# Two-layer conditioned trunk with feed-forward, RWKV and attention mixing

A Trainium2 kernel in Tile, and a series of changes to it. Each change is traced through the code, then its result is given.

The kernel runs two layers, each with the phases `ffn1`, `mix` and `ffn2`, over 1024 channels and 512 tokens. Large products split each float32 operand into a high and a low F32R part, and `mm3` adds three TensorEngine matmuls into PSUM. In `mix`, the Python generators `products`, `inverse`, `rwkv` and `attention` are interleaved by an estimated clock that their yields advance. PSUM is divided among the tags `mm`, `r0`, `r1` and `x`, with two one-bank slots each. Tile supplies the semaphores, and manual dependencies and `tc.issue_after` pin chosen orders.

## The inputs

The reference program's inputs, by name, type and shape:

~~~text
x: float32 [1, 512, 1024]
c: float32 [1, 1024]
w_ada: float32 [2, 1024, 9216]
b_ada: float32 [2, 9216]
g_ffn1: float32 [2, 1024]
w_ffn1_in: float32 [2, 1024, 5632]
w_ffn1_out: float32 [2, 2816, 1024]
g_mix: float32 [2, 1024]
w_mix_in: float32 [2, 1024, 2560]
w_mix_out: float32 [2, 1024, 1024]
att_q_gain: float32 [2, 64]
att_k_gain: float32 [2, 64]
att_sinks: float32 [2, 8]
rwkv_mu: float32 [2, 1024]
rwkv_w0: float32 [2, 256]
rwkv_w_w2: float32 [2, 64, 256]
rwkv_a0: float32 [2, 256]
rwkv_a_w2: float32 [2, 64, 256]
rwkv_g_w2: float32 [2, 128, 256]
rwkv_k_k: float32 [2, 256]
rwkv_k_a: float32 [2, 256]
rwkv_r_k: float32 [2, 4, 64]
rwkv_gn_w: float32 [2, 256]
rwkv_gn_b: float32 [2, 256]
conv_w: float32 [2, 3, 256]
g_ffn2: float32 [2, 1024]
w_ffn2_in: float32 [2, 1024, 5632]
w_ffn2_out: float32 [2, 2816, 1024]
~~~

## The kernel

This version passes the check below. Parts that the changes do not touch are left out, as marked.

~~~python
import math
from contextlib import nullcontext
import concourse.bass as bass
import concourse.tile as tile
from concourse import mybir
from concourse._compat import with_exitstack
F32 = mybir.dt.float32
F32R = mybir.dt.float32r
I32 = mybir.dt.int32
AF = mybir.ActivationFunctionType
ALU = mybir.AluOpType
AXL = mybir.AxisListType
ORDER = mybir.DependencyInfo(mybir.DependencyClass.NoSync, mybir.DependencyReason.DATA)
SYNC = mybir.DependencyInfo(mybir.DependencyClass.Sync, mybir.DependencyReason.DATA)
P = 128
D = 1024
T = 512
L = 2
KD = D // P
FF = 2816
NF = FF // P
EPS = 1e-6
GN_EPS = 64e-5
NB = T // P
CH = 64
NC = T // CH
HB = math.exp(-0.5) / 2
BASE = 16
PAD = 24
PLAN = """
# ... lines 31 to 38 left out
HALF = {"a": slice(0, KD // 2), "b": slice(KD // 2, KD)}
BANK = ("r0", "r0", "mm", "r1", "r1", "mm")
GROUPS = ((0, 12), (12, 22))
STEP = 0.65
PACE = {"rwkv": 1.1, "att": 1.0, "LT": 1.0}
LOG = False
def _columns(spec):
    cols, n = {}, 0
    for name, w in spec:
        cols[name] = (n, n + w)
        n += w
    return cols, n
PAR, NPAR = _columns((
# ... lines 52 to 55 left out
CON, NCON = _columns((
# ... lines 57 to 60 left out
def trunk_kernel(ctx, tc, ins, out, layers=L, phases=("ffn1", "mix", "ffn2")):
    nc = tc.nc
    PSUM = bass.MemoryType.PSUM
    const = ctx.enter_context(tc.tile_pool(name="const", bufs=1))
    small_ = ctx.enter_context(tc.tile_pool(name="small", bufs=2))
    hp_ = ctx.enter_context(tc.tile_pool(name="hres", bufs=1))
    wp = ctx.enter_context(tc.tile_pool(name="wp", bufs=3))
    hnp = [ctx.enter_context(tc.tile_pool(name=n, bufs=KD)) for n in ("hnp", "hnp2")]
    sp = ctx.enter_context(tc.tile_pool(name="sp", bufs=2))
    ps = ctx.enter_context(tc.tile_pool(name="ps", bufs=4, space=PSUM))
    dram = ctx.enter_context(tc.tile_pool(name="dram", bufs=1, space=bass.MemoryType.DRAM))
    tt, stt, ts = nc.vector.tensor_tensor, nc.vector.scalar_tensor_tensor, nc.vector.tensor_scalar
    act, mm = nc.scalar.activation, nc.tensor.matmul
    def E(name="e", dt=F32):
        return sp.tile([P, T], dt, name=name, tag="e", bufs=4)
    BANKS = ("mm", "r0", "r1", "x")
    turn = [0]
    def psum(shape, name, tag="x"):
        return ps.tile(shape, F32, name=name, tag=tag, bufs=2)
    def psmm(tags=("mm",)):
        turn[0] += 1
        return psum([P, T], "ps_mm", tags[turn[0] % len(tags)])
    def weave(x):
        return x.rearrange("p (b a) -> p a b", b=2)
    def paired(acc):
        return acc.rearrange("p (a b) -> p a b", b=2)
    def inorder(x, parts=1):
        return x.rearrange("p (h b a) -> p h b a", h=parts, b=2) if parts > 1 else x.rearrange("p (b a) -> p b a", b=2)
    class Woven:
        def __init__(self, pt, parts=1):
            self.parts = parts
            how = ("p (h a b) -> p h b a", {"h": parts}) if parts > 1 else ("p (a b) -> p b a", {})
            self.view = pt.rearrange(how[0], b=2, **how[1])
        def like(self, x):
            return inorder(x, self.parts)
        def pieces(self, x):
            return [(self.view, self.like(x))] if self.parts == 1 else [(self.view[:, h], self.like(x)[:, h]) for h in range(self.parts)]
    def mm3(acc, w, k, x, sl, start, stop):
        wH, wL, xH, xL = w[0][:, k], w[1][:, k], weave(x[0][:, sl]), weave(x[1][:, sl])
        acc = paired(acc)
        mm(acc, wH, xH, start=start, stop=False)
        mm(acc, wH, xL, start=False, stop=False)
        latest["large"] = mm(acc, wL, xH, start=False, stop=stop)
    latest = {}
    def queue_behind(name):
        return tc.issue_after(latest[name].ins) if name in latest else nullcontext()
    def split(hi, lo, src, behind=None):
        a, d = behind or (None, None)
        with queue_behind(a):
            latest["cast"] = nc.scalar.copy(hi, src)
        with queue_behind(d):
            return nc.vector.tensor_sub(lo, src, hi.bitcast(F32))
    ALL = slice(0, T)
    HALVES = (slice(0, T // 2), slice(T // 2, T))
    rows = (slice(0, CH), slice(CH, P))
    STRIPS = [slice(a, a + 32) for a in range(0, P, 32)]
    cT = const.tile([P, KD], F32, name="cT")
    nc.sync.dma_start(cT, ins["cT"])
    con = const.tile([P, NCON], F32, name="con")
    nc.sync.dma_start(con[:, :P], ins["con"][:, :P])
    h = []
    for i in range(0, KD, 2):
        t = hp_.tile([P, 2, T], F32, name=f"h{i}")
        nc.sync.dma_start(t, ins["xT"][i // 2])
        h += [t[:, 0], t[:, 1]]
    par = const.tile([P, L, NPAR], F32, name="par")
    nc.sync.dma_start(par, ins["par"])
    const.tile([P, PAD], F32, name="pad")
    cact = const.tile([P, KD], F32, name="cact")
    act(cact, cT, AF.Silu)
    ones_f = sp.tile([P, P], F32, name="ones_f", tag="e", bufs=4)
    nc.vector.memset(ones_f, 1.0)
    ones_r = const.tile([P, P], F32R, name="ones_r")
# ... lines 134 to 137 left out
    for name, v in (("eps", EPS), ("eps64", 64 * EPS), ("gneps", GN_EPS), ("nhb", -HB)):
        t = const.tile([P, 1], F32, name=f"v_{name}")
        nc.vector.memset(t, v)
        vals[name] = t
    def prm(l, name):
        a, b = PAR[name]
        return par[:, l, a:b]
    def cst(name):
        a, b = CON[name]
        return con[:, a:b]
    def rep(name, n):
        a = cst(name)
        return a.unsqueeze(1).to_broadcast([P, n, a.shape[1]])
    def rep2(name, n):
        a = cst(name)
        return a.unsqueeze(1).unsqueeze(1).to_broadcast([P, 2, n, a.shape[1]])
# ... lines 154 to 156 left out
    def ada_dot(out_, w, crep):
        stt(w, w, 1.0, crep, ALU.mult, ALU.mult, accum_out=out_)
    silu_c = dram.tile([P, D], F32, name="silu_c", tag="silu_c")
    def ada_crep(pool):
        c = pool.tile([P, D], F32, name="crep", tag="crep", bufs=1)
        nc.sync.dma_start(c, silu_c)
        return c
    def ada_load(w):
        nc.gpsimd.dma_start(w, ins["wadaT"][todo[0]])
        return w, todo.pop(0)
    def ada_sums(cols, crep, behind=None):
        with tc.issue_after(behind.ins) if behind else nullcontext():
            for m, (w, (l, i, k)) in enumerate(cols):
                if (l, i) not in mod:
                    mod[l, i] = const.tile([P, KD], F32, name=f"mod{l}_{i}")
# ... lines 172 to 176 left out
    def ada_steps(pool, crep, n, behind=None):
        cols = []
        for _ in todo[:n]:
            ada_turn[0] += 1
            cols.append(ada_load(pool.tile([P, D], F32, name="wada", tag=("first", "third", "sum1")[ada_turn[0] % 3], bufs=1)))
        ada_sums(cols, crep, behind)
    def ada_until(pool, crep, l, i):
        while todo and todo[0] <= (l, i, KD - 1):
            ada_steps(pool, crep, 1)
    def new_ss():
        return sp.tile([P, T], F32, name="ss", tag="ss")
# ... lines 188 to 195 left out
    def square(i, sl):
        sq = E("sq")[:, sl]
        latest["act"] = act(sq, h[i][:, sl], AF.Square)
        return sq
    def norm(l, g, ish, isc, ss):
        hn = [tuple(hnp[k // 4].tile([P, T], F32R, name=n, tag="hn") for n in ("hnH", "hnL")) for k in range(KD)]
        gm = small_.tile([P, KD], F32, name="gmod", tag="gmod")
        rstd = {}
        def scale(ks=slice(0, KD)):
            stt(gm[:, ks], mod[l, isc][:, ks], 1.0, prm(l, g)[:, ks], ALU.add, ALU.mult)
        def stats(sl, sqs):
# ... lines 207 to 217 left out
        def spread(sl):
            r, pt = rstd[sl.start], psum([P, T // 2], "ps_rstd", "r0" if sl.start else "x")
            for b in range(2):
                mm(pt[:, b * P : (b + 1) * P], r[:, b : b + 1].to_broadcast([P, P]), cst("ident"), start=True, stop=True, is_transpose=True)
            rstd[sl.start] = pt
        def apply(sl, ks=range(KD)):
            for i in ks:
                a, b, sh = hn[i][0][:, sl], hn[i][1][:, sl], mod[l, ish][:, i : i + 1]
                t = E("hn_t")[:, : T // 2]
                stt(t, h[i][:, sl], gm[:, i : i + 1], rstd[sl.start], ALU.mult, ALU.mult)
                latest["act"] = latest["norm_act"] = act(a, t, AF.Identity, bias=sh)
                latest["dve"] = latest["norm_dve"] = stt(b, t, sh, a.bitcast(F32), ALU.add, ALU.subtract)
        return hn, scale, stats, spread, apply
    loads = []
    def load_w(src, n=KD, raw=None, pair=None, behind=None, landed=None):
        w = landed or raw or wp.tile([P, KD, P], F32, name="wraw", tag="wraw", bufs=2)
        wH, wL = pair or (wp.tile([P, KD, P], F32R, name=x, tag=x, bufs=4) for x in ("wH", "wL"))
        if landed is None:
            loads.append(nc.sync.dma_start(w[:, :n], src))
        latest["w"] = split(wH[:, :n], wL[:, :n], w[:, :n], behind)
        return wH, wL
    def projector(srcs, hn, tags, pts=None, ahead=0, ready=(), first=("mm", "mm", "r1")):
        ws = list(ready) if pts is None else [None] * len(pts) + list(ready)
        def fetch(n):
            places = {3: ("norm_act", "norm_dve"), 4: ("act", "dve")} if ready and pts is None else {}
            ws.extend(load_w(s, behind=places.get(len(ws))) for s in srcs[len(ws) : n])
        if pts is None:
            fetch(3)
            pts = [psum([P, T], "ps_mm", tag) for tag in first]
            for sl in HALVES:
                for k in range(KD):
                    for w, pt in zip(ws, pts):
                        mm3(pt[:, sl], w, k, hn[k], sl, k == 0 and sl is HALVES[0], k == KD - 1 and sl is HALVES[1])
                    yield
            whole = [Woven(pt, 2) for pt in pts]
        else:
            whole = [Woven(pt) for pt in pts]
        n0 = len(pts)
        fetch(n0 + ahead)
        yield from whole
        for n in range(n0, len(srcs)):
            fetch(n + 1 + ahead)
            w = ws[n]
            pt = psmm(tags)
            for k in range(KD):
                mm3(pt, w, k, hn[k], ALL, k == 0, k == KD - 1)
                yield
            yield Woven(pt)
    def residual(pt, i, gate, ss, sl=ALL):
        hs = inorder(h[i][:, sl])
        done = stt(hs, Woven(pt).view, gate[:, i : i + 1], hs, ALU.mult, ALU.add)
        add_ss(ss, i, sl)
        return done
    def last_residual(pt, i, gate, ss, sl):
        residual(pt, i, gate, None, sl)
        return None if ss is None else square(i, sl)
    def ffn(l, w_in, w_pair, w_out, hn, im, ss, need, then, first, ready, coming):
        H2 = T // 2
        lo_, hi_ = HALVES
        with tc.tile_pool(name="act", bufs=1) as ap_:
            com = {n: tuple(ap_.tile([P, 4, H2], F32R, name=x, tag="com", bufs=8) for x in ("comH", "comL")) for n in ("P1", "P2", "T3", "T4")}
            n_first = 2 if first is None else 4
            tiles = (t for t in projector([w_in[l, j, g] for j in range(2 * n_first) for g in range(2)], hn, BANKS[:3], first, 1, ready) if t is not None)
            xs, Xs, waiting, done, after, second = {}, {}, [], [None], [None], [None]
            def flush():
                for f in waiting:
                    done[0] = f()
                waiting.clear()
            def hl(w, add_to=None):
                pair = tuple(wp.tile([P, KD, P], F32R, name=x, tag=x, bufs=4) for x in ("wH", "wL"))
                parted = split(*pair, w)
                if add_to is not None:
                    with tc.issue_after(parted.ins):
                        tt(add_to, add_to, w, ALU.add)
                return pair
            def raw(src, tag=None):
                w = (ap_.tile if tag else wp.tile)([P, KD, P], F32, name=tag or "wraw", tag=tag or "wraw", bufs=1 if tag else 2)
                with tc.issue_after(after[0].ins) if after[0] else nullcontext():
                    nc.sync.dma_start(w, src)
                return w
            def plus(w, src):
                nc.gpsimd.dma_start(w, src, accum_op=ALU.add)
            def new_x(p):
                X = tuple(ap_.tile([P, 2, T], F32R, name=x, tag="act", bufs=12) for x in ("actH", "actL"))
                Xs[p] = X
                for i in range(2):
                    xs[2 * p + i] = tuple(x[:, i] for x in X)
                return X
            rows_, sums = [], {}
            def whole(n):
                for k in (2 * n, 2 * n + 4):
                    x = ap_.tile([P, 2, T], F32, name="x", tag="act", bufs=12)
                    for i in range(2):
                        tt(x[:, i], *(t.bitcast(F32) for t in hn[k + i]), ALU.add)
                    rows_.append(x)
            def combine(name):
# ... lines 314 to 316 left out
                q = sums["P2"] if name == "T4" else ap_.tile([P, 4, H2], F32, name="q", tag=tags[name], bufs=1)
# ... lines 318 to 340 left out
            def put(X, sl, x):
                nc.scalar.copy(X[0][:, :, sl], x)
                return tt(X[1][:, :, sl], x, X[0][:, :, sl].bitcast(F32), ALU.subtract)
            def pair_in(p):
                A = lambda g, kh: w_pair[l, p, g, kh]
# ... lines 346 to 349 left out
                X = new_x(p)
                half_ = lambda n: E(n).rearrange("p (i t) -> p i t", i=2)
                S = raw(A(1, 0), ("sum0", "sum1")[p % 2])
# ... lines 353 to 382 left out
                def rest():
                    prod(pD, hl(raw(A(1, 1))), T4, False)
                    tt(flat(gate), vD, flat(gate), ALU.mult)
                    return put(X, lo_, gate)
                waiting.append(rest)
            full = lambda X, n, sl: X[n][:, :, sl].bitcast(F32)
            qs = {}
            def gathered(p, j0):
                b = j0 // 2
                if p == b + 1:
                    qs["P1"] = ap_.tile([P, 4, H2], F32, name="q", tag="crep", bufs=1)
                elif p == b + 2:
                    qs["P2"], qs["T3"] = (ap_.tile([P, 4, H2], F32, name="q", tag="act", bufs=12) for _ in range(2))
# ... lines 396 to 410 left out
            def parted_to(name, q):
                new = tuple(ap_.tile([P, 4, H2], F32R, name=x, tag="com", bufs=8) for x in ("comH", "comL"))
                split(*new, q)
                made[name] = [tuple(t[:, k] for t in new) for k in range(4)]
            def strassen_out(j0, j1):
                kc = j0 + 8
                def last_part():
                    q = qs["P2"]
                    for n in range(2):
                        y, x2 = q[:, 2 * n : 2 * n + 2], Xs[j0 // 2 + 2 + n]
                        stt(y, y, -1.0, full(x2, 0, lo_), ALU.mult, ALU.subtract)
                        tt(y, y, full(x2, 1, lo_), ALU.subtract)
                    parted_to("T4", q)
                B11, B21, B22 = ([tuple(t[:, sl] for t in xs[k0 + k]) for k in range(4)] for k0, sl in ((j0, lo_), (j0 + 4, lo_), (j0 + 4, hi_)))
                ncg = small_.tile([P, KD], F32, name="ncg", tag="gmod")
                ts(ncg, cg, -1.0, None, ALU.mult)
                flat = lambda t: t.rearrange("p i (b a) -> p i b a", b=2)
                half_ = lambda n: E(n).rearrange("p (i t) -> p i t", i=2)
                def parts(u, g, kh):
                    return [(slice(4 * e, 4 * e + 4), w_out[l, 4 * u + 2 * g + e, :, j0 + 4 * kh : j0 + 4 * kh + 4]) for e in range(2)]
                def raw_(srcs, tag=None):
                    w = (ap_.tile if tag else wp.tile)([P, KD, P], F32, name=tag or "wraw", tag=tag or "wraw", bufs=1 if tag else 2)
                    for c, s in srcs:
                        nc.sync.dma_start(w[:, c], s)
                    return w
                def add_(w, srcs):
                    for c, s in srcs:
                        nc.gpsimd.dma_start(w[:, c], s, accum_op=ALU.add)
                def rows_to(i0, gate, sl, x, woven=False):
                    for i in range(2):
                        hs = h[i0 + i][:, sl]
                        if woven:
                            hs = inorder(hs)
                        stt(hs, x[:, i], gate[:, i0 + i : i0 + i + 1], hs, ALU.mult, ALU.add)
# ... lines 445 to 452 left out
                for u in range(2):
# ... lines 454 to 460 left out
                    S = raw_(parts(u, 1, 0), ("sum0", "sum1")[u])
# ... lines 462 to 492 left out
            def pieces(i, g, j0, j1):
                n = (j1 - j0) // 2
                for k0 in (j0, j0 + n):
                    turn_[0] += 1
                    w = None
                    if g and (turn_[0] - 2 * KD - 1) % 6 > 1:
                        w = ap_.tile([P, KD, P], F32, name="wraw", tag="com", bufs=8)
                    elif not g and i < 7 and turn_[0] % 3 == 0:
                        w = ap_.tile([P, KD, P], F32, name="wraw", tag="sum0", bufs=1)
# ... lines 502 to 505 left out
            def beside(m):
                for m_, n in when:
                    if m_ == m:
                        with queue_behind("w" if n_first == 2 and m else None):
                            (combine if type(n) is str else whole)(n)
            crep = ada_crep(ap_) if n_first == 4 else None
            for g, (j0, j1) in enumerate(GROUPS):
                for p in range(j0 // 2, j1 // 2):
                    if p < n_first:
                        X = new_x(p)
                        for j in (2 * p, 2 * p + 1):
# ... lines 517 to 521 left out
                            if n_first == 4 and j < 3:
                                tc.add_manual_dep(casts[j].ins, gated.ins.name, ORDER, reason="the first gates stand before further weights")
# ... lines 524 to 545 left out
                if g == 0:
                    cg = small_.tile([P, KD], F32, name="cg", tag="cg")
# ... lines 548 to 567 left out
            for i in (6, 7):
                for j in (j0, j0 + n):
                    pair = tuple(ap_.tile([P, KD, P], F32R, name=x, tag="com", bufs=8) for x in ("wH", "wL"))
                    last[i, j] = load_w(w_out[l, i, :, j : j + n], n, None, pair)
            raws, nxt = [], []
            for w, t in zip(coming, ("first", "third", "sum1")):
                raws.append(ap_.tile([P, KD, P], F32, name="wraw", tag=t, bufs=1))
                loads.append(nc.sync.dma_start(raws[-1], w))
            def next_weights(n):
                for w in raws[len(nxt) : n]:
                    nxt.append(tuple(wp.tile([P, KD, P], F32R, name=x, tag=x, bufs=4) for x in ("wH", "wL")))
                    split(*nxt[-1], w, ("act", "dve"))
            def third_weights(parts):
                if not parts:
                    parts.extend(wp.tile([P, KD, P], F32R, name=x, tag=x, bufs=4) for x in ("wH", "wL"))
# ... lines 583 to 616 left out
    def mix(l, hn, ss, mp, then, ready):
        wi, wo1, wo2 = ins["wmi"], ins["wmo1"], ins["wmo2"]
        def small(name, w, bufs=2):
            return mp.tile([P, w], F32, name=name, tag=name, bufs=bufs)
        def pair(name):
            pool = hnp[name in ("y4", "y5", "yr")]
            return tuple(pool.tile([P, T], F32R, name=name + n, tag="hn") for n in "HL")
        def S(q, name, shape=(P, T)):
            return mp.tile(list(shape), F32, name=f"{name}{q}", tag=f"s{q}", bufs=8)
        def U(q, name, shape):
            return mp.tile(shape, F32, name=f"{name}{q}", tag=f"u{q}", bufs=4)
        def EQ(q, name):
            return mp.tile([P, T], F32, name=name, tag=f"e{q}", bufs=2)
        def EA(name):
            return mp.tile([P, T], F32, name=name, tag="ea", bufs=3)
        def A(name):
            return mp.tile([P, T], F32, name=name, tag="att", bufs=2)
        def headsum(src, name, tag="x"):
            pt = psum([P, T], name, tag)
            mm(pt, cst("bones"), src, start=True, stop=True)
            return pt
        chunks = lambda t: t.rearrange("p (c t) -> p c t", t=CH)
        blocks = lambda t: t.rearrange("p (b c) -> p b c", c=P)
        lw = mp.tile([P, 2 * P], F32, name="lw", tag="lw")
        nc.sync.dma_start(lw, ins["lora"][l])
        mu, cwp = prm(l, "mu"), prm(l, "cw")
        cm = small_.tile([P, KD], F32, name="cm", tag="cg")
# ... lines 644 to 647 left out
        def shifted(pt, j, z):
            act(pt.like(z), pt.view, AF.Copy, scale=got["om"][:, j : j + 1])
            w = T // (2 * pt.parts)
            for b in range(2 * pt.parts):
                later = z[:, b * w + 1 : min(b * w + w + 1, T)]
                seen = pt.view[:, b] if pt.parts == 1 else pt.view[:, b // 2, b % 2]
                stt(later, seen[:, : later.shape[1]], mu[:, j : j + 1], later, ALU.mult, ALU.add)
            return z
        lead = [None]
        def pe(*args, **kw):
            m = mm(*args, **kw)
            if lead[0] is not None:
                tc.add_manual_dep(m.ins, lead[0].ins.name, ORDER, reason="a step stands behind the large products before it")
                lead[0] = None
            return m
        def turn_(pt, x):
            for b in range(NB):
                pe(pt[:, b], x[:, b * P : (b + 1) * P], cst("ident"), start=True, stop=True, is_transpose=True)
        def roots(srcs, name, bias, scale, low=None):
            n = len(srcs)
            pt = psum([P, n, NB, 2], name)
            for i, x in enumerate(srcs):
                for b in range(NB):
                    for s in STRIPS:
                        pe(pt[s, i, b], x[:, b * P : (b + 1) * P][:, s], cst("bones2")[:, :2], start=True, stop=True)
            r = small(name, n * NB * 2).rearrange("p (n b g) -> p n b g", n=n, g=2)
            if low is not None:
                ts(r, pt, low, None, ALU.max)
                act(r, r, AF.Sqrt)
            else:
                act(r, pt, AF.Sqrt, bias=bias, scale=scale)
            nc.vector.reciprocal(r, r)
            wide = U(0, "wide", [P, n, NB, 2, CH])
            for i in range(n):
                nc.scalar.copy(wide[:, i], r[:, i].unsqueeze(3).to_broadcast([P, NB, 2, CH]))
            return wide
        def spread_heads(r, pts):
            for i, pt in enumerate(pts):
                for b in range(NB):
                    pe(pt[:, b * P : (b + 1) * P], r[:, i, b].rearrange("p g z -> p (g z)"), cst("ident"), start=True, stop=True, is_transpose=True)
            return pts
        def products():
            tiles = projector([wi[l, n] for n in range(20)], hn, ("mm",), ahead=1, ready=ready, first=("mm", "r1", "r1"))
            def tile_():
                pt = None
                while pt is None:
                    pt = next(tiles)
                    if pt is None:
                        yield
                return pt
            def large():
                lead[0] = latest["large"]
            pt = yield from tile_()
            om, w0h, a0h, gqk, omka = (small(n, w, 1) for n, w in (("om", 8), ("w0h", 2), ("a0h", 2), ("gqk", 1), ("omka", 2)))
            ts(omka, prm(l, "ka"), -1.0, 1.0, ALU.mult, ALU.add)
            ts(om, mu, -1.0, 1.0, ALU.mult, ALU.add)
            ts(w0h, prm(l, "w0"), 0.5, None, ALU.mult)
# ... lines 705 to 712 left out
            pt = yield from tile_()
            kt = A("kt")
            nc.scalar.copy(pt.like(kt), pt.view)
            ksq = EA("ksq")
            act(ksq, kt, AF.Square)
            pt = yield from tile_()
            vr = EA("vr")
            nc.scalar.copy(pt.like(vr), pt.view)
            yield
            yield
            yield
            large()
            pv = psum([P, NB, P], "ps_vt")
            turn_(pv, vr)
            V = blocks(A("V"))
            nc.scalar.copy(V, pv)
            qr = mp.tile([P, 4, T], F32, name="qr", tag="qr")
# ... lines 730 to 732 left out
            for i in range(4):
                pt = yield from tile_()
                copied = nc.scalar.copy(pt.like(qr[:, i]), pt.view)
                if i == 0:
                    latest["act"] = copied
                if i == 0:
                    large()
                    rk = roots([ksq], "rk", vals["eps"], 1.0 / CH)
                if i == 1:
                    large()
                    (pk,) = spread_heads(rk, [psum([P, T], "ps_ks")])
                    stt(kt, kt, gqk, pk, ALU.mult, ALU.mult)
                if i % 2 == 0:
                    sqs += (lambda t: [t[:, 0], t[:, 1]])(U(1, "qsq", [P, 2, T]))
                act(pt.like(sqs[i]), pt.view, AF.Square)
            for _ in range(5):
                yield
            large()
            pq = psum([P, T], "ps_q")
            for i in (3, 2, 1, 0):
                pe(pq[32 * i : 32 * i + 32], cst("bones2"), sqs[i], start=True, stop=True)
            root = sqs[0]
            act(root, pq, AF.Sqrt, bias=vals["eps64"])
# ... lines 756 to 770 left out
            gd = shifted((yield from tile_()), 7, mp.tile([P, T], F32, name="gd", tag="gd"))
# ... lines 772 to 775 left out
            for q in range(2):
# ... lines 777 to 782 left out
                cv = mp.tile([P, T], F32, name="conv_y", tag="cv", bufs=1) if q == 0 else EA("conv_y")
# ... lines 784 to 804 left out
            for i in range(KD - 2):
# ... lines 806 to 812 left out
                if i == 0:
                    assert "o" in done
                    cols = []
                    crep = mp.tile([P, 2, D], F32, name="crep", tag="qr")[:, 0]
# ... lines 817 to 829 left out
        def inverse():
            LT = got["LT"]
            NM = CH // BASE
            square = lambda t: t[:, : BASE * BASE].rearrange("p (t u) -> p t u", u=BASE)
            G, V_ = square(EQ(0, "G")), square(EQ(1, "inv"))
            NE, PM = 2 * NB, BASE * (CH + 1)
            PE_ = 2 * NM * PM
            dl = dram.tile([2 * NE * PE_], F32, name="dl", tag="dl", bufs=2)
# ... lines 838 to 847 left out
            for s in range(BASE - 1):
                n = BASE - 1 - s
                t = mp.tile([P, BASE * BASE // 4], F32, name="elim", tag="elim", bufs=2)[:, : n * (s + 1)].rearrange("p (t u) -> p t u", u=s + 1)
# ... lines 851 to 854 left out
            C = EQ(0, "C").rearrange("p (q n u) -> p q n u", q=4, u=BASE)
            di = dram.tile([2 * NE, 2 * NM * BASE, BASE], F32, name="di", tag="di", bufs=2)
            nc.gpsimd.dma_start(di.rearrange("n (m t) u -> (n m) t u", t=BASE), V_)
            nc.gpsimd.dma_start(C[:, :2].rearrange("p q n u -> p (q n) u"), di.rearrange("n p u -> p n u"))
            C_ = [C[:, q] for q in range(2)]
            yield 0, 12.5
            T_, TT = ([S(q, n, (P, 2, NB, CH)) for q in range(2)] for n in ("T", "TT"))
# ... lines 862 to 869 left out
        def rwkv():
            lo, omka = got["lo"], got["omka"]
            cw = [slice(q * P, (q + 1) * P) for q in range(2)]
            R = ("r0", "r1")
            at = [prm(l, n) for n in ("kk", "ka", "rk", "gnw", "gnb")]
            kp, kap, rkp, gnw, gnb = ([p[:, q : q + 1] for q in range(2)] for p in at)
            turn = [0]
            def both():
                turn[0] ^= 1
                return (0, 1) if turn[0] else (1, 0)
            def banks(name):
                return [psum([P, T], name, R[q]) for q in range(2)]
            def sums(src, name, qs, tags=R):
                pt = [psum([P, T], name, t) for t in tags]
                for q in qs:
                    pe(pt[q], cst("bones"), src[q], start=True, stop=True)
                return pt
# ... lines 887 to 914 left out
            AR = [U(q, "AR", [P, 2, NC, CH]) for q in range(2)]
# ... lines 916 to 927 left out
            B_, K_ = ([U(q, n, [P, 2, NB, 2, CH]) for q in range(2)] for n in "BK")
            both_masks = con[:, CON["su"][0] : CON["iu"][1]]
            def pairs(src, to, a0, a1):
                n, qs = a1 - a0, both()
                pts = [[psum([P, NB, n * CH], "ps_c", R[q]) for _ in range(2)] for q in range(2)]
# ... lines 933 to 943 left out
            def quarters(name, n=1, w=CH):
                return [[psum([P, n, NB, w], name, R[q]) for _ in range(2)] for q in range(2)]
            def gathered(pts, j):
                return [(slice(0, P), 0, pts[0][:, j])] + [(rows[c], 1, pts[1][rows[1 - c], j]) for c in range(2)]
            def invert():
                T_, TT = got["T"], got["TT"]
                X = [S(q, "X", (P, 2, NB, CH)) for q in range(2)]
                def each(q, pts, j, lhs, rhs):
                    for b, e, c in corners:
                        pe(pts[q][e][rows[c ^ e], j, b], lhs[q][rows[c], e, b], rhs[q][rows[c], e, b], start=True, stop=True)
                for lev in range(2):
# ... lines 955 to 961 left out
                    for later in held if lev else ():
                        tc.add_manual_dep(later.ins, new.ins.name, ORDER, reason="the inverse goes first")
# ... lines 964 to 970 left out
                    for q in qs:
                        for j, to in ((1, T_), (0, TT))[lev:]:
                            for r, e, x in gathered(pts[q], j):
                                new = tt(to[q][r, e], to[q][r, e], x, ALU.subtract)
                                if lev == 0 and j == 0 and q == qs[1]:
                                    turns.append(new)
                        yield (2.4 - 1.0 * lev if q == qs[0] else 0), 2.8 - 1.2 * lev
            pairs(be, B_, 0, 1)
            LT = [B[:, :, :, 0] for B in B_]
            got["LT"] = LT
            done.add("LT")
            yield 1.4, 1.2
            for q in range(2):
                tt(k_[q], t[q], k_[q], ALU.mult)
                tt(ka[q], k_[q], iP[q], ALU.mult)
            yield 0, 3.2
            AX = [U(q, "AX", [P, 2, NB, 2, CH]) for q in range(2)]
            vN, beN, kaN = ([blocks(S(q, n)) for q in range(2)] for n in ("vN", "beN", "kaN"))
            qs = both()
            pv, pt = banks("ps_beN"), banks("ps_ta")
            for q in qs:
                turn_(blocks(pv[q]), be[q])
                turn_(blocks(pt[q]), AR[q][:, 0].rearrange("p c t -> p (c t)"))
            for q in qs:
                nc.scalar.copy(beN[q], blocks(pv[q]))
                for e in range(2):
                    nc.scalar.copy(AX[q][:, e, :, 0], blocks(pt[q])[:, :, rows[e]])
            yield 1.8, 3.4
            while "r" not in done:
                yield 0, STEP
            bo = [S(q, "bonus") for q in range(2)]
            for q in range(2):
                tt(AR[q][:, 1], chunks(r_[q]), chunks(Pt[q]), ALU.mult)
                stt(bo[q], r_[q], rkp[q], k_[q], ALU.mult, ALU.mult)
            yield 0, 4.2
            pairs(ka, K_, 0, 2)
            yield 2.6, 4.2
            pairs(be, B_, 1, 2)
            yield 1.4, 2.6
            inv = invert()
            while "v" not in done:
                yield next(inv) if "T" in done else (0, STEP)
            qs = both()
            pb = sums(bo, "ps_bo", qs)
            for q in qs:
                tt(bo[q], pb[q], v_[q], ALU.mult)
            yield 1.8, 2.2
            qs = both()
            pv, pt = banks("ps_vN"), banks("ps_kaN")
            for q in qs:
                for b in range(NB):
                    pe(blocks(pv[q])[:, b], v_[q][:, b * P : (b + 1) * P], cst("cen"), start=True, stop=True)
                turn_(blocks(pt[q]), ka[q])
            for q in qs:
                nc.scalar.copy(vN[q], blocks(pv[q]))
                nc.scalar.copy(kaN[q], blocks(pt[q]))
            yield 2.6, 3.2
            qs = both()
            pts = quarters("ps_xv")
            for q in qs:
                for b, e, c in corners:
                    pe(pts[q][e][rows[c ^ e], 0, b], K_[q][rows[c], e, b, 0], vN[q][rows[c], b, rows[e]], start=True, stop=True)
            for q in qs:
                for r, e, x in gathered(pts[q], 0):
                    nc.scalar.copy(AX[q][r, e, :, 1], x)
            yield 1.4, 3.0
            while "T" not in done:
                yield 0, STEP
            yield from inv
            TT = got["TT"]
            Wn = [t.rearrange("p e b a t -> p e b (a t)") for t in AX]
            qs = both()
            pts = quarters("ps_w2", 1, P)
            for q in qs:
# ... lines 1045 to 1051 left out
            GT, N, RT = ([chunks(S(q, n)) for q in range(2)] for n in ("GT", "N", "RT"))
# ... lines 1053 to 1106 left out
            gw = mp.tile([P, 2 * P], F32, name="gw", tag="lw")
# ... lines 1108 to 1124 left out
        def attention():
            kt, V, qr, rq = got["kt"], got["V"], got["qr"], got["rq"]
            snk = prm(l, "sinks").rearrange("p (i g) -> p g i", g=2)
            def scores(b):
                qs = slice(b * P, (b + 1) * P)
                both = [mp.tile([P, 4, P], F32, name="Sc", tag="Sc", bufs=2) for _ in range(2)]
                if b == 0:
                    for Sc in both:
                        nc.gpsimd.memset(Sc, -1e30)
                for i0 in (0, 2):
                    pts = [psum([P, 2, 2, P], "ps_sc") for _ in range(2)]
                    for i in range(2):
                        for g, pt in enumerate(pts):
                            if b:
                                m = pe(pt[:, i].rearrange("p a c -> p (a c)"), qr[rows[g], i0 + i, qs], kt[rows[g], (b - 1) * P : (b + 1) * P], start=True, stop=True)
                            else:
                                m = pe(pt[:, i, 1], qr[rows[g], i0 + i, qs], kt[rows[g], qs], start=True, stop=True)
                            together(m, free[0], SYNC)
                    for Sc, pt in zip(both, pts):
                        if b:
                            nc.scalar.copy(Sc[:, i0 : i0 + 2], pt[:, :, 0])
                        free[0] = nc.vector.copy_predicated(Sc[:, i0 : i0 + 2], rep("mq", 2).bitcast(I32), pt[:, :, 1])
                    if i0 == 0:
                        yield 1.06, 1.8
                return both
            def softmax(b, g, Sc):
                rqb = rq.rearrange("p (b i g) -> p b g i", i=4, g=2)[:, b, g]
                mx = small("mx", 4)
                nc.vector.tensor_reduce(mx, Sc, AXL.X, ALU.max)
                tt(mx, mx, rqb, ALU.mult)
                tt(mx, mx, snk[:, g], ALU.max)
                ts(mx, mx, -1.0, None, ALU.mult)
                es = small("es", 4)
                tt(es, snk[:, g], mx, ALU.add)
                act(es, es, AF.Exp)
                den = small("den", 4)
                for i in range(4):
                    act(Sc[:, i], Sc[:, i], AF.Exp, bias=mx[:, i : i + 1], scale=rqb[:, i : i + 1], accum_out=den[:, i : i + 1])
                return den, es
            made, free = [None], [None]
            def together(m, other, kind=ORDER):
                if other is not None:
                    tc.add_manual_dep(m.ins, other.ins.name, kind, reason="both groups run together")
            def turned(b, Sc):
                pt = psum([P, 4, P], "ps_pt")
                for i in range(4):
                    pe(pt[:, i], Sc[:, i], cst("ident"), start=True, stop=True, is_transpose=True)
                both = []
                for name, src in (("mc", b), ("mp", b - 1))[: 1 + (b > 0)]:
                    t = E("p" + name)
                    made[0] = tt(t.rearrange("p (i q) -> p i q", q=P), pt, rep(name, 4), ALU.mult)
                    if b == 2:
                        held.append(made[0])
                    both.append((t, src))
                return both
            for b in range(NB):
                qs = slice(b * P, (b + 1) * P)
                pm = []
                both = yield from scores(b)
                dens = [softmax(b, g, Sc) for g, Sc in enumerate(both)]
                for g, (Sc, (den, es)) in enumerate(zip(both, dens)):
                    yield 1.06 * (g == 0), 6.4 if g == 0 else 1.2
                    tt(den, den, es, ALU.add)
                    nc.vector.reciprocal(den, den)
                    share = tt(Sc, Sc, den.unsqueeze(2).to_broadcast([P, 4, P]), ALU.mult)
                    for later in turns if (b, g) == (2, 0) else ():
                        tc.add_manual_dep(later.ins, share.ins.name, ORDER, reason="shares go first")
                    yield 0, 1.4
                    pm.append(turned(b, Sc))
                yield 0.4, 3.0
                po = psum([P, 4, P], "ps_av")
                for n in range(len(pm[0])):
                    for g in range(2):
                        t, src = pm[g][n]
                        m = pe(po[rows[g]].rearrange("p i q -> p (i q)"), V[:, src, rows[g]], t, start=n == 0, stop=n == len(pm[0]) - 1)
                        together(m, made[0])
                free[0] = nc.scalar.copy(qr[:, :, qs], po)
                yield 1.9, 1.0
            done.add("ya")
        prod = products()
        live, ready_, waiting = {}, {}, {"rwkv": rwkv, "att": attention, "LT": inverse}
        clock, more, stuck = 0.0, True, False
        while more or live:
            for n in [n for n in waiting if n in done]:
                live[n], ready_[n] = waiting.pop(n)(), clock
            n = min(live, key=ready_.get, default=None)
            if n and (ready_[n] <= clock or stuck or not more):
                clock = max(clock, ready_[n])
                lead[0] = latest["large"]
                step = next(live[n], None)
                if step is None:
# ... lines 1216 to 1262 left out
    def normed(n, ss):
        l, p = seq[n]
        g, im = what[p]
        return norm(l, g, im, im + 1, ss)
    def begin(pool):
        hn = [tuple(hnp[k // 4].tile([P, T], F32R, name=n, tag="hn") for n in ("hnH", "hnL")) for k in range(KD)]
        g1 = prm(0, "g1")
        bsh, bsc = (prm(0, "b_ada")[:, i * KD : (i + 1) * KD] for i in range(2))
        col = {n: pool.tile([P, KD], F32, name=n, tag=n) for n in ("gb", "sc", "sh", "gm0", "sh0")}
        behind = {}
        def pin(e, m):
            if e in behind:
                tc.add_manual_dep(m.ins, behind[e].ins.name, ORDER, reason="the opening keeps its order")
            behind[e] = m
            return m
        wa, wf = {}, {}
        def fetch(token):
            n = int(token[1])
            if token[0] == "a":
                w = wa[n] = pool.tile([P, 2 * D], F32, name="wada", tag="wada", bufs=4)
                pin("SP", nc.sync.dma_start(w, ins["wa0"][n]))
            else:
                if n not in wf:
                    wf[n] = pool.tile([P, KD, P], F32, name="wfirst", tag="wfirst", bufs=6)
# ... lines 1287 to 1289 left out
        def warm(n):
            for _ in range(n):
                pin("PE", mm(pw.rearrange("p (a b) -> p a b", b=P), ones_r, wide, start=True, stop=True))
        cz = pool.tile([P, KD, CH // 2], F32, name="cz", tag="cz")
# ... lines 1294 to 1296 left out
        crep = pool.tile([P, D], F32, name="crep", tag="crep")
# ... lines 1298 to 1303 left out
        for i in range(KD):
            sqs[i] = pool.tile([P, T], F32, name="sqs", tag="z", bufs=KD)
# ... lines 1306 to 1319 left out
        r = pool.tile([P, P], F32, name="rstd_t", tag="rstd_t")
# ... lines 1321 to 1325 left out
        def finish(c, sc, sh):
            pin("ACT", act(col["gm0"][:, c], sc, AF.Identity, bias=col["gb"][:, c], scale=g1[:, c]))
            pin("ACT", act(col["sh0"][:, c], sh, AF.Identity, bias=bsh[:, c]))
        def dot(k, name, half):
            w = wa[k][:, half : half + D]
            pin("DVE", stt(w, w, 1.0, crep, ALU.mult, ALU.mult, accum_out=col[name][:, k : k + 1]))
        more = {"ada0": "a4 w5b", "ada1": "a5 w4b w1b w2b", "e2": "a6 w3b w0b", "e3": "a7"}
        def step(token):
# ... lines 1334 to 1345 left out
            if kind in ("wH", "wL"):
                n, part_ = int(k[0]), HALF[k[1]]
                if n not in ws:
                    home, bufs = (wp, 4) if n < 4 else (pool, 2)
                    ws[n] = tuple(home.tile([P, KD, P], F32R, name=x, tag=x, bufs=bufs) for x in ("wH", "wL"))
# ... lines 1351 to 1361 left out
            if kind == "z":
                zs[k] = pool.tile([P, T], F32, name="z", tag="z", bufs=KD)
# ... lines 1364 to 1375 left out
            elif kind == "part":
                part[k] = pool.tile([P, 2 * P], F32, name="part", tag="part", bufs=2)
# ... lines 1378 to 1399 left out
        for _ in range(2):
            cols.append((pool.tile([P, 2 * D], F32, name="wada", tag="wada", bufs=4)[:, :D], todo[0]))
            pin("SP", nc.sync.dma_start(cols[-1][0], ins["wadaT"][todo.pop(0)]))
        landed = [pool.tile([P, KD, P], F32, name="wfirst", tag="wfirst", bufs=6) for _ in range(2)]
# ... lines 1404 to 1407 left out
        tc.add_manual_dep(kept.ins, behind["DVE"].ins.name, SYNC, reason="after the opening's loads")
# ... lines 1409 to 1412 left out
    with tc.tile_pool(name="first", bufs=1) as fp:
        hn, first, ready, casts = begin(fp)
    for n, (l, p) in enumerate(seq):
# ... lines 1416 to 1422 left out
        def then():
            if nss is None:
                return [lambda *_: None] * 3
            nhn, scale, *steps = normed(n + 1, nss)
            nxt.append(nhn)
            scale()
            return steps
        if p == "mix":
            with tc.tile_pool(name="mix", bufs=1) as mp:
# ... lines 1432 to 1471 left out
    def cols(v, n):
        return v.reshape(L, n, P).transpose(2, 0, 1)
    def twice(v):
        return np.concatenate([v, v], axis=1).T[:, :, None]
# ... lines 1476 to 1485 left out
    def lower(k, u, v):
        return (u >> (k + 1) == v >> (k + 1)) & ((u >> k) & 1 == 1) & ((v >> k) & 1 == 0)
# ... lines 1488 to 1492 left out
def kernel(**inputs):
# ... lines 1494 to 1498 left out
    ins = {k[3:]: nc.dram_tensor(k, v.shape, mybir.dt.from_np(v.dtype), kind="ExternalInput").ap() for k, v in arrays.items()}
    out = nc.dram_tensor("out", (KD, P, T), F32, kind="ExternalOutput").ap()
# ... lines 1501 to 1505 left out
~~~

## The check

Each version is built for the chip and then run in the instruction-level simulator with its race detector on. The run must end, and the outputs must be finite and agree with the reference within bounds. A version can fail by a data race (a PSUM bank conflict among them), a semaphore race, a deadlock, NaN or inf, wrong values, a read of memory that it has not written, or a refusal by the build. The simulator fills memory that was never written with NaN and refuses most reads of bytes that still belong to an earlier tile. Tile gives a tile its slot at its first write; tiles of one tag take their slots in the order in which the code first writes them, while other ready work may be reordered; a deadlock over slots is found when the kernel is built.

## Change 1, to the kernel above

~~~diff
--- before.py
+++ after.py
@@ -663,6 +663,18 @@
         def turn_(pt, x):
             for b in range(NB):
                 pe(pt[:, b], x[:, b * P : (b + 1) * P], cst("ident"), start=True, stop=True, is_transpose=True)
+        def crossed(pts, src, rhs, parts=rows, **kw):
+            for b in range(NB):
+                for s in range(2):
+                    for c in parts:
+                        for q in range(2):
+                            r = rows[s ^ q]
+                            pe(pts[q][c, b, r], src(q, b)[r, c], rhs[r, r], start=True, stop=True, **kw)
+        def turn_both(pts, src):
+            crossed([blocks(pt) for pt in pts], src, cst("ident"), (slice(0, P),), is_transpose=True)
+            return pts
+        def blocks_of(xs):
+            return lambda q, b: xs[q][:, b * P : (b + 1) * P]
         def roots(srcs, name, bias, scale, low=None):
             n = len(srcs)
             pt = psum([P, n, NB, 2], name)
@@ -682,9 +694,12 @@
                 nc.scalar.copy(wide[:, i], r[:, i].unsqueeze(3).to_broadcast([P, NB, 2, CH]))
             return wide
         def spread_heads(r, pts):
+            heads = lambda i, b: r[:, i, b].rearrange("p g z -> p (g z)")
+            if len(pts) == 2:
+                return turn_both(pts, heads)
             for i, pt in enumerate(pts):
                 for b in range(NB):
-                    pe(pt[:, b * P : (b + 1) * P], r[:, i, b].rearrange("p g z -> p (g z)"), cst("ident"), start=True, stop=True, is_transpose=True)
+                    pe(pt[:, b * P : (b + 1) * P], heads(i, b), cst("ident"), start=True, stop=True, is_transpose=True)
             return pts
         def products():
             tiles = projector([wi[l, n] for n in range(20)], hn, ("mm",), ahead=1, ready=ready, first=("mm", "r1", "r1"))
@@ -988,9 +1003,8 @@
             vN, beN, kaN = ([blocks(S(q, n)) for q in range(2)] for n in ("vN", "beN", "kaN"))
             qs = both()
             pv, pt = banks("ps_beN"), banks("ps_ta")
-            for q in qs:
-                turn_(blocks(pv[q]), be[q])
-                turn_(blocks(pt[q]), AR[q][:, 0].rearrange("p c t -> p (c t)"))
+            turn_both(pv, blocks_of(be))
+            turn_both(pt, blocks_of([x[:, 0].rearrange("p c t -> p (c t)") for x in AR]))
             for q in qs:
                 nc.scalar.copy(beN[q], blocks(pv[q]))
                 for e in range(2):
@@ -1017,10 +1031,8 @@
             yield 1.8, 2.2
             qs = both()
             pv, pt = banks("ps_vN"), banks("ps_kaN")
-            for q in qs:
-                for b in range(NB):
-                    pe(blocks(pv[q])[:, b], v_[q][:, b * P : (b + 1) * P], cst("cen"), start=True, stop=True)
-                turn_(blocks(pt[q]), ka[q])
+            crossed([blocks(x) for x in pv], blocks_of(v_), cst("cen"))
+            turn_both(pt, blocks_of(ka))
             for q in qs:
                 nc.scalar.copy(vN[q], blocks(pv[q]))
                 nc.scalar.copy(kaN[q], blocks(pt[q]))
~~~

The change splits the paired transposes in `spread_heads` and `rwkv`, and the `cen` product, into 64-row pieces that alternate between the two `q` tiles. Two things are to be checked: whether matmuls on different row groups never write one PSUM bank at the same time, and whether the pieces of `crossed` add up to the full product, with `cst("cen")` zero outside its diagonal blocks.

With two tiles, `spread_heads` now returns `turn_both(pts, heads)`, where `parts` is the one slice of 128 partitions. For `b` = 0 the loops issue, in this order: `rows[0]` into `pts[0]` columns 0-63, `rows[1]` into `pts[1]` columns 64-127, `rows[1]` into `pts[0]` columns 64-127, `rows[0]` into `pts[1]` columns 0-63. `blocks` gives each tile 4 x 128 fp32 columns, which is 2 KiB, one bank.

The first and third matmuls therefore come from row tiles at partitions 0 and 64, and both write all four quadrants of the bank of `pts[0]`. Between them stands one matmul into the other bank. The Trainium skill's PSUM page states that different row tiles may not write one bank at once and that software must synchronize them. PE issue order lets them overlap, so they collide.

For `cst("cen")`, each piece contracts 64 rows into the same 64 columns, so the sum is complete exactly when both off-diagonal blocks are zero. That condition cannot remove the race on the tiles of `spread_heads`.

Verdict: it fails with a data race.

Result: the version failed with a data race.

~~~text
PsumBankConflict: PSUM bank conflict (core 0): PE WRITE(ps_kk_4099) and the earlier PE WRITE(ps_kk_4099) both use PSUM bank 3, partitions 0-31, and nothing orders them: the earlier instruction is PE instruction #2513 and engine PE is only synchronized with PE instructions through #2496. PSUM collision: two Tensor Engine matmuls from different row tiles (stationary operands at SBUF partitions 0 and 64, tiling mode 64x128) write the same PSUM bank quadrant (partitions 0-127 and 0-127) without ordering. The PE array runs different row tiles of one tiling mode concurrently; on trn2 this is NRT error 1004 (PSUM_COLLISION) at 4 or more fp32 columns per matmul and silently wrong sums at 1-2 columns. Order the two with a semaphore wait, or put them on different banks. (neuron-cc's scheduler fences such pairs, in a pass concourse does not run; Tile serializes the accesses to each PSUM bank.)
[cut]
~~~

## Change 2, to the kernel above

~~~diff
--- before.py
+++ after.py
@@ -1134,12 +1134,13 @@
                 for i0 in (0, 2):
                     pts = [psum([P, 2, 2, P], "ps_sc") for _ in range(2)]
                     for i in range(2):
-                        for g, pt in enumerate(pts):
-                            if b:
-                                m = pe(pt[:, i].rearrange("p a c -> p (a c)"), qr[rows[g], i0 + i, qs], kt[rows[g], (b - 1) * P : (b + 1) * P], start=True, stop=True)
-                            else:
-                                m = pe(pt[:, i, 1], qr[rows[g], i0 + i, qs], kt[rows[g], qs], start=True, stop=True)
-                            together(m, free[0], SYNC)
+                        for c, r in enumerate(rows):
+                            keys = slice(c * CH if b else P, (c + 3) * CH)
+                            for g, pt in enumerate(pts):
+                                to = pt[r, i].rearrange("p a c -> p (a c)")[:, keys]
+                                at = (b - 1) * P
+                                m = pe(to, qr[rows[g], i0 + i, qs][:, r], kt[rows[g], at + keys.start : at + keys.stop], start=True, stop=True)
+                                together(m, free[0], SYNC)
                     for Sc, pt in zip(both, pts):
                         if b:
                             nc.scalar.copy(Sc[:, i0 : i0 + 2], pt[:, :, 0])
~~~

The change splits each score product in `scores` into two 64-query halves, each against only 192 of the 256 keys, or fewer in block 0. Two things are to be checked: whether every element of `pt` read by `nc.scalar.copy` and `copy_predicated` has been written for that tile, and whether each half's `keys` slice covers all scores that the `mq` selection keeps.

`keys = slice(c * CH if b else P, (c + 3) * CH)` gives, in block 0, columns 128-191 for the lower 64 queries and 128-255 for the upper 64. In later blocks it gives 0-191 and 64-255. The reads keep their full shape: `copy_predicated` takes `pt[:, :, 1]`, all 128 partitions and columns 128-255. So in block 0, partitions 0-63 of columns 192-255 are read with no matmul having written them. From block 1 on, `nc.scalar.copy` of `pt[:, :, 0]` also reads partitions 64-127 of columns 0-63 unwritten.

A `ps_sc` tile fills one bank and takes one of the two slots of tag `x`. `pq = psum([P, T], "ps_q")` shares that tag, and its four strips cover all 128 partitions and 512 columns. The skipped words still belong to that earlier tile, and the simulator refuses the read.

As to `mq`, it selects what reaches `Sc` and leaves the operand `pt[:, :, 1]` whole. If it is zero at the lower half's missing keys and set at the upper half's, a chip would discard the stale words unharmed; the read itself is what breaks the check.

Verdict: it reads memory that it has not written, or goes out of bounds.

Result: the version read memory that it had not written, or went out of bounds.

~~~text
RuntimeError: Attempt to read data for psum tensor ps_sc_4415 (id: 99) accessed memory that's potentially conflicting with
  - ps_q_4387 (line 79, id: 96)
~~~

## Change 3, to the kernel above

~~~diff
--- before.py
+++ after.py
@@ -663,6 +663,18 @@
         def turn_(pt, x):
             for b in range(NB):
                 pe(pt[:, b], x[:, b * P : (b + 1) * P], cst("ident"), start=True, stop=True, is_transpose=True)
+        def crossed(pts, src, rhs, parts=rows, **kw):
+            for b in range(NB):
+                for s in range(2):
+                    for c in parts:
+                        for q in range(2):
+                            r = rows[s ^ q]
+                            pe(pts[q][c, b, r], src(q, b)[r, c], rhs[r, r], start=True, stop=True, **kw)
+        def turn_both(pts, src):
+            crossed([blocks(pt) for pt in pts], src, cst("ident"), (slice(0, P),), is_transpose=True)
+            return pts
+        def blocks_of(xs):
+            return lambda q, b: xs[q][:, b * P : (b + 1) * P]
         def roots(srcs, name, bias, scale, low=None):
             n = len(srcs)
             pt = psum([P, n, NB, 2], name)
@@ -988,9 +1000,8 @@
             vN, beN, kaN = ([blocks(S(q, n)) for q in range(2)] for n in ("vN", "beN", "kaN"))
             qs = both()
             pv, pt = banks("ps_beN"), banks("ps_ta")
-            for q in qs:
-                turn_(blocks(pv[q]), be[q])
-                turn_(blocks(pt[q]), AR[q][:, 0].rearrange("p c t -> p (c t)"))
+            turn_both(pv, blocks_of(be))
+            turn_both(pt, blocks_of([x[:, 0].rearrange("p c t -> p (c t)") for x in AR]))
             for q in qs:
                 nc.scalar.copy(beN[q], blocks(pv[q]))
                 for e in range(2):
~~~

The change replaces the full-height transposes of `be` and of the first half of `AR` with 64-row transposes that alternate between the two `q` tiles. Two things are to be checked: whether matmuls on different row groups never write the same bank of `pv` or `pt` at the same time, and whether `crossed` fills every block in the layout the copies to `beN` and `AX` expect.

`banks("ps_beN")` makes two tiles of 512 fp32 columns, 2 KiB or one bank each, under `r0` and `r1`. `turn_both(pv, blocks_of(be))` walks `b`, `s`, then `q` with `r = rows[s ^ q]`. For `b` = 0 the first matmul takes `be[0]` rows 0-63 into `pv[0]` columns 0-63. The second takes `be[1]` rows 64-127 into `pv[1]`. The third takes `be[0]` rows 64-127 into `pv[0]` columns 64-127.

The first and third use row tiles at partitions 0 and 64 and write all 128 partitions of one bank, with only a matmul for the other bank between them. The Trainium skill's PSUM page guards PSUM by bank and quadrant, not by address, so disjoint columns do not help: two row tiles of one tiling mode writing one bank and quadrant raise a collision unless software orders them. Nothing but PE issue order separates this pair, so the writes to `ps_beN` race.

The layout itself is right. Over `s`, each `q` and `b` receives both halves `r`, so `blocks(pv[q])` and `blocks(pt[q])[:, :, rows[e]]` would hold the old transposes. The collision precedes those copies.

Verdict: it fails with a data race.

Result: the version failed with a data race.

~~~text
PsumBankConflict: PSUM bank conflict (core 0): PE WRITE(ps_beN_4329) and the earlier PE WRITE(ps_beN_4329) both use PSUM bank 2, partitions 0-31, and nothing orders them: the earlier instruction is PE instruction #2648 and engine PE is only synchronized with PE instructions through #2619. PSUM collision: two Tensor Engine matmuls from different row tiles (stationary operands at SBUF partitions 0 and 64, tiling mode 64x128) write the same PSUM bank quadrant (partitions 0-127 and 0-127) without ordering. The PE array runs different row tiles of one tiling mode concurrently; on trn2 this is NRT error 1004 (PSUM_COLLISION) at 4 or more fp32 columns per matmul and silently wrong sums at 1-2 columns. Order the two with a semaphore wait, or put them on different banks. (neuron-cc's scheduler fences such pairs, in a pass concourse does not run; Tile serializes the accesses to each PSUM bank.)
[cut]
~~~

## Change 4, to the kernel above

This one passes the check and is taken as given; a later change starts from it.

~~~diff
--- before.py
+++ after.py
@@ -663,6 +663,18 @@
         def turn_(pt, x):
             for b in range(NB):
                 pe(pt[:, b], x[:, b * P : (b + 1) * P], cst("ident"), start=True, stop=True, is_transpose=True)
+        heads = lambda pt: pt.rearrange("p (q b z) -> p q b z", q=2, z=CH)
+        def by_heads(pts, xs, rhs, parts=rows, **kw):
+            for b in range(NB):
+                for q in range(2):
+                    for c in parts:
+                        for e, r in enumerate(rows):
+                            pe(heads(pts[e])[c, q, b], xs[q][r, b * P : (b + 1) * P][:, c], rhs[r, r], start=True, stop=True, **kw)
+        def turn_heads(pts, xs):
+            by_heads(pts, xs, cst("ident"), (slice(0, P),), is_transpose=True)
+        def join(to, pts, q):
+            for e, r in enumerate(rows):
+                nc.scalar.copy(to[:, :, r], heads(pts[e])[:, q])
         def roots(srcs, name, bias, scale, low=None):
             n = len(srcs)
             pt = psum([P, n, NB, 2], name)
@@ -718,14 +730,6 @@
             pt = yield from tile_()
             vr = EA("vr")
             nc.scalar.copy(pt.like(vr), pt.view)
-            yield
-            yield
-            yield
-            large()
-            pv = psum([P, NB, P], "ps_vt")
-            turn_(pv, vr)
-            V = blocks(A("V"))
-            nc.scalar.copy(V, pv)
             qr = mp.tile([P, 4, T], F32, name="qr", tag="qr")
             rq = small("rq", NB * 8)
             rq4 = rq.rearrange("p (b i g) -> p b i g", i=4, g=2)
@@ -737,6 +741,10 @@
                     latest["act"] = copied
                 if i == 0:
                     large()
+                    pv = psum([P, NB, P], "ps_vt")
+                    turn_(pv, vr)
+                    V = blocks(A("V"))
+                    nc.scalar.copy(V, pv)
                     rk = roots([ksq], "rk", vals["eps"], 1.0 / CH)
                 if i == 1:
                     large()
@@ -988,14 +996,13 @@
             vN, beN, kaN = ([blocks(S(q, n)) for q in range(2)] for n in ("vN", "beN", "kaN"))
             qs = both()
             pv, pt = banks("ps_beN"), banks("ps_ta")
+            turn_heads(pv, be)
+            turn_heads(pt, [x[:, 0].rearrange("p c t -> p (c t)") for x in AR])
             for q in qs:
-                turn_(blocks(pv[q]), be[q])
-                turn_(blocks(pt[q]), AR[q][:, 0].rearrange("p c t -> p (c t)"))
-            for q in qs:
-                nc.scalar.copy(beN[q], blocks(pv[q]))
+                join(beN[q], pv, q)
                 for e in range(2):
-                    nc.scalar.copy(AX[q][:, e, :, 0], blocks(pt[q])[:, :, rows[e]])
-            yield 1.8, 3.4
+                    nc.scalar.copy(AX[q][:, e, :, 0], heads(pt[e])[:, q])
+            yield 1.0, 3.8
             while "r" not in done:
                 yield 0, STEP
             bo = [S(q, "bonus") for q in range(2)]
@@ -1017,14 +1024,12 @@
             yield 1.8, 2.2
             qs = both()
             pv, pt = banks("ps_vN"), banks("ps_kaN")
+            by_heads(pv, v_, cst("cen"))
+            turn_heads(pt, ka)
             for q in qs:
-                for b in range(NB):
-                    pe(blocks(pv[q])[:, b], v_[q][:, b * P : (b + 1) * P], cst("cen"), start=True, stop=True)
-                turn_(blocks(pt[q]), ka[q])
-            for q in qs:
-                nc.scalar.copy(vN[q], blocks(pv[q]))
-                nc.scalar.copy(kaN[q], blocks(pt[q]))
-            yield 2.6, 3.2
+                join(vN[q], pv, q)
+                join(kaN[q], pt, q)
+            yield 1.5, 3.6
             qs = both()
             pts = quarters("ps_xv")
             for q in qs:
~~~

## Change 5, on top of change 4

This one passes the check and is taken as given; later changes start from it.

~~~diff
--- before.py
+++ after.py
@@ -730,6 +730,14 @@
             pt = yield from tile_()
             vr = EA("vr")
             nc.scalar.copy(pt.like(vr), pt.view)
+            yield
+            yield
+            yield
+            large()
+            pv = psum([P, NB, P], "ps_vt")
+            turn_(pv, vr)
+            V = blocks(A("V"))
+            nc.scalar.copy(V, pv)
             qr = mp.tile([P, 4, T], F32, name="qr", tag="qr")
             rq = small("rq", NB * 8)
             rq4 = rq.rearrange("p (b i g) -> p b i g", i=4, g=2)
@@ -741,10 +749,6 @@
                     latest["act"] = copied
                 if i == 0:
                     large()
-                    pv = psum([P, NB, P], "ps_vt")
-                    turn_(pv, vr)
-                    V = blocks(A("V"))
-                    nc.scalar.copy(V, pv)
                     rk = roots([ksq], "rk", vals["eps"], 1.0 / CH)
                 if i == 1:
                     large()
@@ -1170,41 +1174,55 @@
             def together(m, other, kind=ORDER):
                 if other is not None:
                     tc.add_manual_dep(m.ins, other.ins.name, kind, reason="both groups run together")
-            def turned(b, Sc):
-                pt = psum([P, 4, P], "ps_pt")
+            def turned(b, both):
+                pts = [psum([P, 2, 4, CH], "ps_pt") for _ in range(2)]
                 for i in range(4):
-                    pe(pt[:, i], Sc[:, i], cst("ident"), start=True, stop=True, is_transpose=True)
-                both = []
-                for name, src in (("mc", b), ("mp", b - 1))[: 1 + (b > 0)]:
-                    t = E("p" + name)
-                    made[0] = tt(t.rearrange("p (i q) -> p i q", q=P), pt, rep(name, 4), ALU.mult)
-                    if b == 2:
-                        held.append(made[0])
-                    both.append((t, src))
-                return both
+                    for g, Sc in enumerate(both):
+                        for r, pt in zip(rows, pts):
+                            pe(pt[:, g, i], Sc[r, i], cst("ident")[r, r], start=True, stop=True, is_transpose=True)
+                shares = {}
+                for name, n in (("mc", 1), ("mp", 0), ("mc", 0), ("mp", 1)):
+                    if name == "mc" or b:
+                        t = E("p" + name).rearrange("p (g i q) -> p g i q", g=2, i=4)
+                        mask = cst(name)[:, rows[n]].unsqueeze(1).unsqueeze(1).to_broadcast([P, 2, 4, CH])
+                        made[0] = tt(t, pts[n], mask, ALU.mult)
+                        if b == 2:
+                            held.append(made[0])
+                        shares[name, n] = t
+                return shares
+            def values(b, shares):
+                po = [psum([P, 4, CH], "ps_av") for _ in range(2)]
+                begun = set()
+                def add(name, n, keys, last):
+                    src = b if name == "mc" else b - 1
+                    for g in range(2):
+                        t = shares[name, n][keys, g]
+                        m = pe(po[n][rows[g]], V[keys, src, rows[g]], t, start=n not in begun, stop=last)
+                        together(m, made[0])
+                    begun.add(n)
+                add("mc", 1, slice(0, P), not b)
+                if b:
+                    add("mp", 0, slice(0, P), False)
+                add("mc", 0, rows[0], True)
+                if b:
+                    add("mp", 1, rows[1], True)
+                for n in range(2):
+                    free[0] = nc.scalar.copy(qr[:, :, b * P + n * CH : b * P + (n + 1) * CH], po[n])
             for b in range(NB):
-                qs = slice(b * P, (b + 1) * P)
-                pm = []
                 both = yield from scores(b)
                 dens = [softmax(b, g, Sc) for g, Sc in enumerate(both)]
+                yield 1.06, 6.4
                 for g, (Sc, (den, es)) in enumerate(zip(both, dens)):
-                    yield 1.06 * (g == 0), 6.4 if g == 0 else 1.2
                     tt(den, den, es, ALU.add)
                     nc.vector.reciprocal(den, den)
                     share = tt(Sc, Sc, den.unsqueeze(2).to_broadcast([P, 4, P]), ALU.mult)
                     for later in turns if (b, g) == (2, 0) else ():
                         tc.add_manual_dep(later.ins, share.ins.name, ORDER, reason="shares go first")
-                    yield 0, 1.4
-                    pm.append(turned(b, Sc))
-                yield 0.4, 3.0
-                po = psum([P, 4, P], "ps_av")
-                for n in range(len(pm[0])):
-                    for g in range(2):
-                        t, src = pm[g][n]
-                        m = pe(po[rows[g]].rearrange("p i q -> p (i q)"), V[:, src, rows[g]], t, start=n == 0, stop=n == len(pm[0]) - 1)
-                        together(m, made[0])
-                free[0] = nc.scalar.copy(qr[:, :, qs], po)
-                yield 1.9, 1.0
+                yield 0, 2.6
+                shares = turned(b, both)
+                yield 0.5, 4.2
+                values(b, shares)
+                yield 1.4, 1.0
             done.add("ya")
         prod = products()
         live, ready_, waiting = {}, {}, {"rwkv": rwkv, "att": attention, "LT": inverse}
~~~

## Change 6, on top of change 5

~~~diff
--- before.py
+++ after.py
@@ -730,14 +730,6 @@
             pt = yield from tile_()
             vr = EA("vr")
             nc.scalar.copy(pt.like(vr), pt.view)
-            yield
-            yield
-            yield
-            large()
-            pv = psum([P, NB, P], "ps_vt")
-            turn_(pv, vr)
-            V = blocks(A("V"))
-            nc.scalar.copy(V, pv)
             qr = mp.tile([P, 4, T], F32, name="qr", tag="qr")
             rq = small("rq", NB * 8)
             rq4 = rq.rearrange("p (b i g) -> p b i g", i=4, g=2)
@@ -749,6 +741,10 @@
                     latest["act"] = copied
                 if i == 0:
                     large()
+                    pv = psum([P, NB, P], "ps_vt")
+                    turn_(pv, vr)
+                    V = blocks(A("V"))
+                    nc.scalar.copy(V, pv)
                     rk = roots([ksq], "rk", vals["eps"], 1.0 / CH)
                 if i == 1:
                     large()
@@ -1143,18 +1139,19 @@
                 for i0 in (0, 2):
                     pts = [psum([P, 2, 2, P], "ps_sc") for _ in range(2)]
                     for i in range(2):
-                        for g, pt in enumerate(pts):
-                            if b:
-                                m = pe(pt[:, i].rearrange("p a c -> p (a c)"), qr[rows[g], i0 + i, qs], kt[rows[g], (b - 1) * P : (b + 1) * P], start=True, stop=True)
-                            else:
-                                m = pe(pt[:, i, 1], qr[rows[g], i0 + i, qs], kt[rows[g], qs], start=True, stop=True)
-                            together(m, free[0], SYNC)
+                        for c, r in enumerate(rows):
+                            keys = slice(c * CH if b else P, (c + 3) * CH)
+                            for g, pt in enumerate(pts):
+                                to = pt[r, i].rearrange("p a c -> p (a c)")[:, keys]
+                                at = (b - 1) * P
+                                m = pe(to, qr[rows[g], i0 + i, qs][:, r], kt[rows[g], at + keys.start : at + keys.stop], start=True, stop=True)
+                                together(m, free[0], SYNC)
                     for Sc, pt in zip(both, pts):
                         if b:
                             nc.scalar.copy(Sc[:, i0 : i0 + 2], pt[:, :, 0])
                         free[0] = nc.vector.copy_predicated(Sc[:, i0 : i0 + 2], rep("mq", 2).bitcast(I32), pt[:, :, 1])
                     if i0 == 0:
-                        yield 1.06, 1.8
+                        yield 0.75, 1.8
                 return both
             def softmax(b, g, Sc):
                 rqb = rq.rearrange("p (b i g) -> p b g i", i=4, g=2)[:, b, g]
@@ -1211,7 +1208,7 @@
             for b in range(NB):
                 both = yield from scores(b)
                 dens = [softmax(b, g, Sc) for g, Sc in enumerate(both)]
-                yield 1.06, 6.4
+                yield 0.75, 6.4
                 for g, (Sc, (den, es)) in enumerate(zip(both, dens)):
                     tt(den, den, es, ALU.add)
                     nc.vector.reciprocal(den, den)
~~~

The change moves the `vr` transpose into the first query step again, splits the score products into query halves with shortened key ranges, and lowers two attention yields. Two things are to be checked: whether every element of `pt` that `nc.scalar.copy` and `copy_predicated` read has been written, and whether the moved `pv` and `V` and the new interleaving leave an order without a slot deadlock.

`for c, r in enumerate(rows)` writes `pt[r, i]` only at `keys`. For `b` = 0 that is columns 128-191 on partitions 0-63 and 128-255 on partitions 64-127. `copy_predicated` reads `pt[:, :, 1]`, columns 128-255 on all 128 partitions. A 64 x 64 corner for each `i` is therefore read without a write, already in the pass `i0` = 0 of block 0. In later blocks `nc.scalar.copy` adds partitions 64-127, columns 0-63.

`ps_sc` takes a one-bank slot of tag `x`, which has two. `ps_q` uses the same tag, and its four 32-partition products fill all 512 columns on every partition. The corner still belongs to that earlier tile, so the read is refused. `mq` chooses what lands in `Sc` but does not narrow the operand; on a chip, stale words at its zero elements would simply be dropped.

The moved `pv` is written by `turn_(pv, vr)` and emptied by `nc.scalar.copy(V, pv)` right before `roots` asks for its own `x` tile, so it waits for nothing later. The two lowered yields change the clock, and through it the interleaving, but no value of it writes the missing corner.

Verdict: it reads memory that it has not written, or goes out of bounds.

Result: the version read memory that it had not written, or went out of bounds.

~~~text
RuntimeError: Attempt to read data for psum tensor ps_sc_4433 (id: 99) accessed memory that's potentially conflicting with
  - ps_q_4384 (line 79, id: 96)
~~~
